# A change to a kernel

A Trainium2 kernel in Tile for eight cores. Each change is traced through the code before it is run; then its result is given, and at the end why.

## The inputs

From the reference program:

~~~python
D_MODEL = 1024
BATCH = 1
SEQ = 1024
DEPTH = 1
ATT_HEADS = 8
ATT_HEAD_DIM = 64
ATT_WIDTH = ATT_HEADS * ATT_HEAD_DIM
Q_BLOCK = 128
FORGET_BIAS_CENTER = 2.0
GM_GROUPS = 4
GM_GROUP_DIM = 128
GM_WIDTH = GM_GROUPS * GM_GROUP_DIM
GM_CHUNK = 128
PEER_HEADS = 8
PEER_KEY_DIM = 256
PEER_HALF = PEER_KEY_DIM // 2
N_KEYS = 128
N_EXPERTS = N_KEYS * N_KEYS
PEER_TOPK = 16
PEER_TOK_BLOCK = 128
IN_COLS = 3 * ATT_WIDTH + ATT_HEADS + 2 * GM_WIDTH + 2 * D_MODEL
SPLIT_POINTS = (ATT_WIDTH, 2 * ATT_WIDTH, 3 * ATT_WIDTH, 3 * ATT_WIDTH + ATT_HEADS,
                3 * ATT_WIDTH + ATT_HEADS + 2 * GM_WIDTH,
                3 * ATT_WIDTH + ATT_HEADS + 2 * GM_WIDTH + D_MODEL)
EPS = 1e-6
kernel_name = "fox_gmlp_peer_adaln_hybrid"
_drawn_inputs = setup_float32
def setup_float32(seed: int = 0) -> dict:
    key = jax.random.key(0)
    ks = jax.random.split(key, 20)
    nrm = jax.random.normal
    L, D = DEPTH, D_MODEL
    return {
        "x": nrm(ks[0], (BATCH, SEQ, D), jnp.float32),
        "c": nrm(ks[1], (BATCH, D), jnp.float32),
        "w_mod": nrm(ks[2], (L, D, 6 * D), jnp.float32) * (0.5 * D ** -0.5),
        "b_mod": nrm(ks[3], (L, 6 * D), jnp.float32) * 0.02,
        "norm1_g": 1.0 + 0.05 * nrm(ks[4], (L, D), jnp.float32),
        "w_in": nrm(ks[5], (L, D, IN_COLS), jnp.float32) * D ** -0.5,
        "b_forget": FORGET_BIAS_CENTER + 0.5 * nrm(ks[6], (L, ATT_HEADS), jnp.float32),
        "ln_v_g": 1.0 + 0.05 * nrm(ks[7], (L, GM_WIDTH), jnp.float32),
        "w_spatial": nrm(ks[8], (L, GM_GROUPS, GM_CHUNK, GM_CHUNK), jnp.float32) * GM_CHUNK ** -0.5,
        "b_spatial": 1.0 + 0.1 * nrm(ks[9], (L, GM_GROUPS, GM_CHUNK), jnp.float32),
        "w_branch_a": nrm(ks[10], (L, ATT_WIDTH, D), jnp.float32) * ATT_WIDTH ** -0.5,
        "w_branch_b": nrm(ks[11], (L, GM_WIDTH, D), jnp.float32) * GM_WIDTH ** -0.5,
        "w_out": nrm(ks[12], (L, D, D), jnp.float32) * D ** -0.5,
        "norm2_g": 1.0 + 0.05 * nrm(ks[13], (L, D), jnp.float32),
        "w_query": nrm(ks[14], (L, D, PEER_HEADS * PEER_KEY_DIM), jnp.float32) * D ** -0.5,
        "sub_keys": nrm(ks[15], (L, PEER_HEADS, 2, N_KEYS, PEER_HALF), jnp.float32) * PEER_HALF ** -0.5,
        "expert_u": nrm(ks[16], (L, N_EXPERTS, D), jnp.float32) * D ** -0.5,
        "expert_v": nrm(ks[17], (L, N_EXPERTS, D), jnp.float32) * PEER_HEADS ** -0.5,
        "final_g": 1.0 + 0.05 * nrm(ks[18], (D,), jnp.float32),
    }
def setup_float32(seed=0):
    import zlib
    import numpy as np
    out = dict(_drawn_inputs(seed))
    spreads = {}
    factors = {'b_mod': 3.358,
     'norm1_g': 4.522,
     'b_forget': 2.716,
     'ln_v_g': 8.0,
     'b_spatial': 4.318,
     'norm2_g': 14.066}
    for name, (base, spread) in spreads.items():
        noise = np.random.default_rng([zlib.crc32(name.encode()), seed]).standard_normal(out[name].shape)
        drawn = base * np.exp(spread * noise) if base else spread * noise
        out[name] = __import__('jax').numpy.asarray(drawn.astype(out[name].dtype))
    for name, factor in factors.items():
        out[name] = (out[name] * factor).astype(out[name].dtype)
    return out
def setup_inputs():
    return {k: jnp.asarray(v).astype(jnp.bfloat16) for k, v in setup_float32(0).items()}
~~~

## The kernel

This version passes the check below. Parts that the changes do not touch are left out, as marked.

~~~python
import numpy as np
import ml_dtypes
import concourse.bass as bass
from concourse import mybir
AF = mybir.ActivationFunctionType
OP = mybir.AluOpType
AX = mybir.AxisListType
F32 = mybir.dt.float32
BF16 = mybir.dt.bfloat16
I32 = mybir.dt.int32
U16 = mybir.dt.uint16
PS = bass.MemoryType.PSUM
GROUPS = [list(range(8))]
EPS = 1e-6
CORES = ("core_a", "core_b", "hbm")
TC = 16
def input_shard_spec():
    return {
        "w_mod": (None, None, CORES),
        "b_mod": (None, CORES),
        "b_forget": (None, CORES),
        "expert_u": (None, CORES, None),
        "expert_v": (None, CORES, None),
    }
def _consts():
    bf = ml_dtypes.bfloat16
    ident = np.eye(128, dtype=np.float32)
    tri = np.triu(np.ones((128, 128), np.float32))
# ... lines 29 to 34 left out
    iota = np.tile(np.arange(128, dtype=np.int32), (128, 1))
    iob = np.repeat(np.arange(128, dtype=np.float32), TC)[None, :]
    return dict(
        identb=ident.astype(bf), identf=ident, tri=tri, neg=neg.astype(bf), negt=neg.T.astype(bf),
        mask=mask, iota=iota, iob=iob.astype(bf),
    )
def kernel(tc, ins, outs):
    nc = tc.nc
    out = outs[0]
    V, A, T, G, S = nc.vector, nc.scalar, nc.tensor, nc.gpsimd, nc.sync
    KB = 1024
    pid = nc.sync.partition_id()
    cd = {k: nc.inline_tensor(np.ascontiguousarray(v), name="k_" + k) for k, v in _consts().items()}
    with (
        tc.tile_pool(name="m", bufs=1) as m,
        tc.tile_pool(name="sm", bufs=1) as sm,
        tc.tile_pool(name="psum", bufs=1, space=PS) as psum,
    ):
        def at(kb, shape, dt, name, bufs=1):
            return m.tile(shape, dt, name=name, tag=name, offset=int(kb * KB), bufs=bufs)
        def ps1(shape, dt=F32, name="ps1"):
            return psum.tile(shape, dt, name=name, tag="b1", bufs=4)
        def ps2(shape, dt=F32, name="ps2"):
            return psum.tile(shape, dt, name=name, tag="b2", bufs=2)
        identb = sm.tile([128, 128], BF16, name="identb")
        identf = sm.tile([128, 128], F32, name="identf")
        iota = sm.tile([128, 128], I32, name="iota")
        mod_cols = sm.tile([128, 48], F32, name="mod_cols")
        ng = sm.tile([128, 2, 8], BF16, name="ng")
        mhalf = sm.tile([128, 1], F32, name="mhalf")
        epst = sm.tile([128, 1], F32, name="epst")
        c_sb = sm.tile([128, 8], BF16, name="c_sb")
        bfor = sm.tile([128, 1], BF16, name="bfor")
        mask8 = sm.tile([112, 8], F32, name="mask8")
        tiles = (tc, ins, out, nc, pid, cd, at, ps1, ps2, m, sm)
        with tc.manual_schedule():
            _body(*tiles, identb, identf, iota, mod_cols, ng, mhalf, epst, c_sb, bfor, mask8)
def _body(tc, ins, out, nc, pid, cd, at, ps1, ps2, m, sm, identb, identf, iota, mod_cols, ng, mhalf, epst, c_sb, bfor,
          mask8):
    V, A, T, G, S = nc.vector, nc.scalar, nc.tensor, nc.gpsimd, nc.sync
    KB = 1024
    A.preload_act_table_set("natural_log_exp_and_others")
    S.dma_start(out=c_sb[:], in_=ins["c"][0, :].rearrange("(p k) -> p k", p=128))
    w_mod = at(90, [128, 8, 768], BF16, "w_mod")
    wmd = ins["w_mod"][0].rearrange("(p k) m -> p k m", p=128)
    S.dma_start(out=w_mod[:, 0:4], in_=wmd[:, 0:4])
    S.dma_start(out=w_mod[:, 4:8], in_=wmd[:, 4:8])
    b_mod = at(50, [1, 768], BF16, "b_mod")
    S.dma_start(out=b_mod[:], in_=ins["b_mod"][:, :])
    S.dma_start(out=identb[:], in_=cd["identb"][:, :])
    def ring(name):
        return m.tile([128, 1024], BF16, name=name, tag="ring", offset=122 * KB, bufs=8)
# ... lines 87 to 89 left out
    def xload(b):
        xt = ring("xt")
        S.dma_start(out=xt[:], in_=ins["x"][0, b * 128:(b + 1) * 128, :])
        xs.append(xt)
    def wload(c0, c1, src):
        S.dma_start(out=wall[:, :, c0:c1], in_=w_in[:, :, bass.ds(src, c1 - c0)])
# ... lines 96 to 105 left out
        A.dma_start(out=ng[:, w, :], in_=ins[nm][0, :].rearrange("(k p) -> p k", p=128))
    A.dma_start(out=bfor[:], in_=ins["b_forget"][0:1, 0:1].broadcast_to([128, 1]))
    A.dma_start(out=identf[:], in_=cd["identf"][:, :])
    tri = at(6, [128, 128], F32, "tri")
    neg = at(4, [128, 128], BF16, "neg")
    negt = at(4.25, [128, 128], BF16, "negt")
    lng = at(6.5, [128, 512], BF16, "lng")
    wsp = at(7.5, [128, 4, 128], BF16, "wsp")
    bsp = at(8.5, [128, 4, 128], BF16, "bsp")
    kn = at(10, [128, 16, 128], BF16, "kn")
    S.dma_start(out=mask8[:], in_=cd["mask"][:, :])
    S.dma_start(out=tri[:], in_=cd["tri"][:, :])
    S.dma_start(out=neg[:], in_=cd["neg"][:, :])
    S.dma_start(out=negt[:], in_=cd["negt"][:, :])
    wload(321, 449, pid * 128 + 2568)
    wload(449, 577, pid * 128 + 3592)
    S.dma_start(out=wsp[:], in_=ins["w_spatial"][0].rearrange("g t s -> t g s"))
    S.dma_start(out=lng[:], in_=ins["ln_v_g"][0:1, :].broadcast_to([128, 512]))
    S.dma_start(out=bsp[:], in_=ins["b_spatial"][0:1].broadcast_to([128, 4, 128]))
    S.dma_start(out=kn[:], in_=ins["sub_keys"][0].rearrange("h p (a j) d -> (h p a) j d", j=16))
    V.memset(mhalf[:], -0.5)
    V.memset(epst[:], EPS)
    qT = at(186.5, [112, 1024], BF16, "qT")
    kT = at(188.5, [112, 1024], BF16, "kT")
    vb = at(199.75, [128, 8, 65], BF16, "vb")
    one = sm.tile([128, 128], F32, name="one")
    lf = sm.tile([128, 9], F32, name="lf")
    cp = sm.tile([128, 88], BF16, name="cp")
    mp = sm.tile([128, 112], BF16, name="mp")
# ... lines 135 to 142 left out
    sc = sm.tile([128, 8], F32, name="sc")
    sil = sm.tile([128, 8], BF16, name="sil")
# ... lines 145 to 153 left out
    for j in range(2):
        V.tensor_tensor(mrow[:, j * 384:(j + 1) * 384], pms[j][:], b_mod[:, j * 384:(j + 1) * 384], OP.add)
    mod8 = at(56, [8, 768], F32, "mod8")
    with tc.collective(replica_groups=GROUPS, shared_outs=[mod8[:]], sems=1) as cc:
        inc = cc.remote_dma_broadcast_einops(
            mod8[:], mrow[:], remote_sem=cc.sems[0], repeat="R p f -> S (R p) f")
        cc.wait_inc(cc.sems[0], inc, acquire=[mod8[:]])
    wb = at(138, [128, 4, 1024], BF16, "wb")
    S.dma_start(out=wb[:], in_=ins["w_branch_b"][0].rearrange("(k p) m -> p k m", p=128))
    wa = at(90, [128, 4, 1024], BF16, "wa")
    S.dma_start(out=wa[:], in_=ins["w_branch_a"][0].rearrange("(k p) m -> p k m", p=128))
    x_own = at(180.5, [128, 1024], BF16, "x_own")
    S.dma_start(out=x_own[:], in_=ins["x"][0, bass.ds(pid * 128, 128), :])
    wo = at(106, [128, 8, 1024], BF16, "wo")
    S.dma_start(out=wo[:], in_=ins["w_out"][0].rearrange("(k p) m -> p k m", p=128))
    mdram = nc.dram_tensor("mod_scratch", [8, 768], F32)
    mflat = mdram[:, :].rearrange("r f -> (r f)")
    S.dma_start(out=mdram[:, :], in_=mod8[:])
    xT = at(74, [128, 8, 1024], BF16, "xT")
    ssq = sm.tile([128, 8], F32, name="ssq")
    rst = sm.tile([128, 8], F32, name="rst")
    a1 = sm.tile([128, 8], F32, name="a1")
    a2 = sm.tile([128, 8], F32, name="a2")
    shb = sm.tile([128, 8, 2], BF16, name="shb")
# ... lines 178 to 196 left out
    rhl = sm.tile([128, 8, 2], BF16, name="rhl")
    V.tensor_copy(rhl[:, :, 0], rst[:])
    V.tensor_tensor(rhl[:, :, 1], rst[:], rhl[:, :, 0], OP.subtract)
    V.scalar_tensor_tensor(a2[:], mod_cols[:, 32:40], 1.0, ng[:, 1, :], OP.add, OP.mult)
    for k in range(8):
        A.activation(wm[:, k, 193:321], wall[:, k, 193:321], AF.Copy, scale=a1[:, k:k + 1])
    for k in range(8):
        G.tensor_scalar(wm[:, k, 321:577], wall[:, k, 321:577], a1[:, k:k + 1], None, OP.mult)
    pbv = ps1([128, 65], name="pbv")
    for k in range(8):
        for w in range(2):
            T.matmul(pbv[:], shb[:, k, w:w + 1].broadcast_to([128, 128]), wall[:, k, 128:193],
                     start=k + w == 0, stop=k + w == 8)
    pbq = ps1([128, 2], name="pbq")
    for k in range(8):
        T.matmul(pbq[:], wall[:, k, 0:128], shb[:, k, :], start=k == 0, stop=k == 7)
    vbias = sm.tile([128, 65], F32, name="vbias")
    biasq = sm.tile([128, 1], F32, name="biasq")
    bias3 = sm.tile([128, 3], F32, name="bias3")
    bq8 = sm.tile([128, 1], F32, name="bq8")
    fbias = sm.tile([128, 1], F32, name="fbias")
# ... lines 218 to 231 left out
    def qkmm(h):
        pq = ps1([128, 512], name="pq")
        for k in range(8):
            T.matmul(pq[:], wm[:, k, 0:128], xT[:, k, h * 512:(h + 1) * 512], start=k == 0, stop=k == 7)
        pqs.append(pq)
    qkmm(0)
    vt = at(195, [128, 8, 65], F32, "vt")
    fl = sm.tile([128, 8], F32, name="fl")
    nab = sm.tile([128, 8], F32, name="nab")
    lex = sm.tile([128, 8], F32, name="lex")
# ... lines 242 to 255 left out
    def qk_evac(h):
        hs = slice(h * 512, (h + 1) * 512)
        qk = at(170.5, [128, 512], F32, "qk", bufs=2)
        V.tensor_tensor(qk[:], pqs[h][:], rb[:, hs], OP.mult)
        A.activation(qT[0:64, hs], qk[0:64, :], AF.Identity, scale=0.125, bias=bq8[0:64, :])
        A.activation(kT[0:64, hs], qk[64:128, :], AF.Identity, bias=biasq[64:128, :])
    zs = at(164.5, [128, 8, 128], BF16, "zs")
    zg = at(166.5, [128, 8, 2, 128], BF16, "zg")
    def zmm(n, h):
        pz = ps1([128, 512], name="pz")
        for k in range(8):
            T.matmul(pz[:], wm[:, k, 193 + n * 128:321 + n * 128], xT[:, k, h * 512:(h + 1) * 512],
                     start=k == 0, stop=k == 7)
        return pz
    zts = {}
    def zcopy(h, pz):
        zts[h] = at(66 + 2 * h, [128, 512], F32, "zt0%d" % h)
        A.copy(zts[h][:], pz[:])
    def zevac(n, h, pz):
        zt = at(70, [128, 512], F32, "zt", bufs=2)
        V.tensor_tensor(zt[:], pz[:], rb[:, h * 512:(h + 1) * 512], OP.mult)
        A.activation(zg[:, h * 4:(h + 1) * 4, n - 1, :], zt[:].rearrange("p (b t) -> p b t", b=4), AF.Identity,
                     bias=bias3[:, n:n + 1])
    r1 = sm.tile([128, 8], F32, name="r1")
    r2 = sm.tile([128, 8], F32, name="r2")
    V.tensor_copy(cp[:, 64:72], pc[:])
    V.tensor_tensor(r1[:], pc[:], cp[:, 64:72], OP.subtract)
    V.tensor_copy(cp[:, 72:80], r1[:])
    V.tensor_tensor(r2[:], r1[:], cp[:, 72:80], OP.subtract)
    V.tensor_copy(cp[:, 80:88], r2[:])
    qk_evac(0)
    pz00 = zmm(0, 0)
    pct = ps1([88, 128], BF16, name="pct")
    T.transpose(pct[:], cp[:], identb[:])
    def cumrows(hf):
        ms = slice(4 * hf, 4 * hf + 4)
        V.tensor_tensor(kT[64:88, hf * 512:(hf + 1) * 512].rearrange("p (b k) -> p b k", b=4),
                        pct[64:88, :].unsqueeze(1).broadcast_to([24, 4, 128]),
                        mask8[64:88, ms].unsqueeze(2).broadcast_to([24, 4, 128]), OP.mult)
    cumrows(0)
    pbc = ps1([128, 3, 2], name="pbc")
    for n, c0 in enumerate((193, 321, 449)):
        for k in range(8):
            T.matmul(pbc[:, n, :], wall[:, k, c0:c0 + 128], shb[:, k, :], start=k == 0, stop=k == 7)
    qk_evac(1)
    V.tensor_reduce(bias3[:], pbc[:], AX.X, OP.add)
    mxs = sm.tile([128, 8], F32, name="mxs")
    mres = sm.tile([128, 8], F32, name="mres")
    pT = at(190.5, [128, 36, 128], BF16, "pT")
    off = {}
    o = 0
    for hf in range(2):
        for j in range(4 * hf + 4):
            off[hf, j] = o
            o += hf * 4 + 4 - max(j, hf * 4)
    def smm(i):
        n = (i + 1) * 128
        sp = ps2([128, 1024], name="sp")
        for c0 in range(0, n, 512):
            c1 = min(n, c0 + 512)
            last = c1 == n
            T.matmul(sp[:, c0:c1], qT[0:88, i * 128:n], kT[0:88, c0:c1], start=True, stop=not last)
            if last:
                T.matmul(sp[:, i * 128:n], identb[:], neg[:], start=False, stop=True)
        return sp
    def smx(i, sp):
        V.tensor_reduce(mxs[:, i:i + 1], sp[:, 0:(i + 1) * 128], AX.X, OP.max, negate=True)
    def mparts(hf):
        ms = slice(4 * hf, 4 * hf + 4)
        V.tensor_copy(mp[:, 96 + 4 * hf:100 + 4 * hf], mxs[:, ms])
        V.tensor_tensor(mres[:, ms], mxs[:, ms], mp[:, 96 + 4 * hf:100 + 4 * hf], OP.subtract)
        V.tensor_copy(mp[:, 104 + 4 * hf:108 + 4 * hf], mres[:, ms])
        pmt = ps1([112, 128], BF16, name="pmt")
        T.transpose(pmt[:], mp[:], identb[:])
        return pmt
    def mrows(hf, pmt):
        V.tensor_tensor(qT[96:112, hf * 512:hf * 512 + 512].rearrange("p (b k) -> p b k", b=4),
                        pmt[96:112, :].unsqueeze(1).broadcast_to([16, 4, 128]),
                        mask8[96:112, 4 * hf:4 * hf + 4].unsqueeze(2).broadcast_to([16, 4, 128]), OP.mult)
    def pexp(hf, j):
        q0 = max(j * 128, hf * 512)
        n = hf * 512 + 512 - q0
        st_ = ps1([128, 512], name="st_")
        diag = j >= 4 * hf
        T.matmul(st_[:, 0:n], kT[:, j * 128:(j + 1) * 128], qT[:, q0:q0 + n], start=True, stop=not diag)
        if diag:
            T.matmul(st_[:, 0:128], identb[:], negt[:], start=False, stop=True)
        o = off[hf, j]
        A.activation(pT[:, o:o + n // 128, :], st_[:, 0:n].rearrange("p (b q) -> p b q", q=128), AF.Exp)
    yT = at(151, [128, 1024], BF16, "yT")
    def pvy(hf):
        py = ps1([128, 4, 128], name="py")
        for i in range(4 * hf, 4 * hf + 4):
            for j in range(i + 1):
                T.matmul(py[:, i % 4, 0:65], pT[:, off[hf, j] + i - max(j, 4 * hf), :], vb[:, j, :],
                         start=j == 0, stop=j == i)
        return py
    def yout(hf, py):
        rs = sm.tile([128, 4], F32, name="rs", tag="rs", bufs=2)
        ysc = at(153, [128, 4, 2, 64], BF16, "ysc", bufs=2)
        V.reciprocal(rs[:], py[:, :, 64])
        V.tensor_tensor(ysc[:], py[:, :, 0:64].unsqueeze(2).broadcast_to([128, 4, 2, 64]),
                        rs[:].unsqueeze(2).unsqueeze(3).broadcast_to([128, 4, 2, 64]), OP.mult)
        pyt = ps1([128, 4, 128], BF16, name="pyt")
        for i in range(4):
            T.transpose(pyt[:, i, :], ysc[:, i].rearrange("t w d -> t (w d)"), identb[:])
        return V.tensor_copy(yT[:, hf * 512:(hf + 1) * 512].rearrange("p (b q) -> p b q", b=4), pyt[:])
    zr = at(170.5, [128, 8, 128], BF16, "zr")
    zgr = at(172.5, [128, 8, 2, 128], BF16, "zgr")
    ya = at(102, [128, 8, 128], BF16, "ya")
    yp = at(104, [128, 4, 128], BF16, "yp")
    zcopy(0, pz00)
    A.preload_act_table_set("exp_and_others")
    for i in range(4):
        smx(i, smm(i))
    pz01 = zmm(0, 1)
    zcopy(1, pz01)
    cumrows(1)
    pmt = mparts(0)
    smx(4, smm(4))
    mrows(0, pmt)
    sp = smm(5)
    for j in range(4):
        pexp(0, j)
    smx(5, sp)
    smx(6, smm(6))
    smx(7, smm(7))
    pyA = pvy(0)
    pmt = mparts(1)
    mrows(1, pmt)
    for h in range(2):
        V.tensor_tensor(zts[h][:], zts[h][:], rb[:, h * 512:(h + 1) * 512], OP.mult)
    for j in range(4):
        pexp(1, j)
    pz10 = zmm(1, 0)
    for j in range(4, 8):
        pexp(1, j)
    yout(0, pyA)
    pyB = pvy(1)
    y_done = yout(1, pyB)
    for h in range(2):
        A.activation(zs[:, h * 4:(h + 1) * 4, :], zts[h][:].rearrange("p (b t) -> p b t", b=4), AF.Gelu_apprx_tanh,
                     bias=bias3[:, 0:1])
    zevac(1, 0, pz10)
    for n, h in ((1, 1), (2, 0), (2, 1)):
        pz = zmm(n, h)
        zevac(n, h, pz)
    rv = sm.tile([128, 1], F32, name="rv")
    with tc.collective(replica_groups=GROUPS, shared_outs=[zr[:], zgr[:], ya[:]], sems=3) as cc:
        inc1 = cc.remote_dma_broadcast_einops(
            ya[:], yT[:], remote_sem=cc.sems[1], rearrange="R p (S t) -> S p R t")
        inc0 = cc.remote_dma_broadcast_einops(
            zr[:], zs[:].rearrange("p r t -> p (r t)"), remote_sem=cc.sems[0], rearrange="R p (S f) -> S p R f")
        cc.wait_inc(cc.sems[0], inc0, acquire=[zr[:]])
        inc2 = cc.remote_dma_broadcast_einops(
            zgr[:].rearrange("p r n t -> p r (n t)"), zg[:].rearrange("p r n t -> p (r n t)"),
            remote_sem=cc.sems[2], rearrange="R p (S f) -> S p R f")
        cc.wait_inc(cc.sems[1], inc1, acquire=[ya[:]])
        cc.wait_inc(cc.sems[2], inc2, acquire=[zgr[:]])
    keysT = at(0, [128, 16, 128], BF16, "keysT")
    def keys_tr(l8):
        pk = ps1([128, 8, 128], BF16, name="pk")
        for n in range(8):
            T.transpose(pk[:, n, :], kn[:, l8 * 8 + n, :], identb[:])
        A.copy(keysT[:].rearrange("d l (a j) -> d j l a", j=16)[:, l8 * 8:l8 * 8 + 8],
               pk[:].rearrange("d j (l a) -> d j l a", a=8))
    g1row = at(176.5, [128, 1024], F32, "g1row")
    S.dma_start(out=g1row[:], in_=mflat[2048:3072].unsqueeze(0).broadcast_to([128, 1024]))
    V.tensor_scalar(g1row[:], g1row[:], 0.5, None, OP.mult)
    wsT = at(157.5, [128, 4, 128], BF16, "wsT")
    pw = ps1([128, 4, 128], BF16, name="pw")
    for g in range(4):
        T.transpose(pw[:, g, :], wsp[:, g, :], identb[:])
    V.tensor_tensor(wsT[:], pw[:], tri[:].unsqueeze(1).broadcast_to([128, 4, 128]), OP.mult)
    keys_tr(0)
    keys_tr(1)
    uT = at(10, [128, 8, 2048], BF16, "uT")
    uns = {}
    def uload(e):
        uns[e] = ring("un")
        return S.dma_start(out=uns[e][:], in_=ins["expert_u"][0, e * 128:(e + 1) * 128, :])
    def after(late, early):
        tc.add_manual_dep(late.ins, early.ins.name, mybir.DependencyInfo(
            mybir.DependencyClass.Sync, mybir.DependencyReason.DATA), reason="issue order of loads and exchanges")
    def utr(e, eng):
        pu = ps1([128, 8, 128], BF16, name="pu")
        for k in range(8):
            T.transpose(pu[:, k, :], uns[e][:, k * 128:(k + 1) * 128], identb[:])
        if eng is A:
            A.copy(uT[:, :, e * 128:(e + 1) * 128], pu[:])
        else:
            V.tensor_copy(uT[:, :, e * 128:(e + 1) * 128], pu[:])
    for e in range(8):
        d = uload(e)
        if e == 4:
            after(d, y_done)
    wqs = []
    wqd = ins["w_query"][0].rearrange("(k p) m -> p k m", p=128)
    for n in range(4):
        w = at(42 + 8 * n, [128, 2, 2048], BF16, "wq%d" % n)
        S.dma_start(out=w[:], in_=wqd[:, 2 * n:2 * n + 2])
        wqs.append(w)
    pvv = ps1([128, 4, 128], BF16, name="pvv")
    for g in range(4):
        T.transpose(pvv[:, g, :], zr[:, 4 + g, :], identb[:])
    for e in range(2):
        utr(e, A)
    st = sm.tile([128, 6], F32, name="st")
    mv = sm.tile([128, 2], F32, name="mv")
    vl = at(146, [128, 512], F32, "vl")
    vl2 = at(148, [128, 512], BF16, "vl2")
    V.bn_stats(st[:], pvv[:].rearrange("p g t -> p (g t)"))
    V.bn_aggr(mv[:], st[:])
    V.tensor_scalar(rv[:], mv[:, 1:2], EPS, None, OP.add)
    G.tensor_tensor(rv[:], rv[:], mhalf[:], OP.pow)
    V.tensor_scalar(vl[:], pvv[:].rearrange("p g t -> p (g t)"), mv[:, 0:1], rv[:], OP.subtract, OP.mult)
    V.tensor_tensor(vl2[:], vl[:], lng[:], OP.mult)
    gt = at(160.5, [128, 8, 2, 128], F32, "gt")
    for n in range(2):
        A.activation(gt[:, :, n, :], zgr[:, :, n, :], AF.Tanh, scale=0.5)
    pmx = ps1([128, 4, 128], name="pmx")
    for g in range(4):
        T.matmul(pmx[:, g, :], vl2[:, g * 128:(g + 1) * 128], wsT[:, g, :], start=True, stop=True)
    ybf = at(158.5, [128, 4, 128], F32, "ybf")
    ybT = at(149, [128, 4, 128], BF16, "ybT")
    V.tensor_tensor(ybf[:], pmx[:], bsp[:], OP.add)
    V.tensor_tensor(ybT[:], ybf[:], zr[:, 0:4, :], OP.mult)
    ma = at(186.5, [128, 8, 128], F32, "ma")
    mb = at(182.5, [128, 8, 128], F32, "mb")
    mgT = at(190.5, [128, 8, 128], BF16, "mgT")
    for w in range(2):
        V.tensor_copy(yp[64 * w:64 * w + 64], ya[64 * w:64 * w + 64].rearrange("p (n w) t -> p n w t", w=2)[:, :, w, :])
    pa = ps2([128, 8, 128], name="pa")
    for n in range(8):
        for k in range(4):
            T.matmul(pa[:, n, :], wa[:, k, n * 128:(n + 1) * 128], yp[:, k, :], start=k == 0, stop=k == 3)
    pb = ps2([128, 8, 128], name="pb")
    for n in range(8):
        for k in range(4):
            T.matmul(pb[:, n, :], wb[:, k, n * 128:(n + 1) * 128], ybT[:, k, :], start=k == 0, stop=k == 3)
    V.scalar_tensor_tensor(ma[:], gt[:, :, 0, :], 1.0, pa[:], OP.add, OP.mult)
    for n in range(0, 8, 4):
        V.scalar_tensor_tensor(mb[:, n:n + 4], gt[:, n:n + 4, 1, :], 1.0, pb[:, n:n + 4], OP.add, OP.mult)
        V.tensor_tensor(mgT[:, n:n + 4], ma[:, n:n + 4], mb[:, n:n + 4], OP.add)
    for e in range(2, 4):
        utr(e, A)
    for e in range(8, 12):
        uload(e)
    h2T = at(4, [128, 8, 128], BF16, "h2T")
    x1 = at(6, [128, 1024], F32, "x1")
    ss2 = sm.tile([128, 2], F32, name="ss2")
    rs2 = sm.tile([128, 1], F32, name="rs2")
    t1 = at(192.5, [128, 1024], F32, "t1")
    for h in range(2):
        hs = slice(h * 512, (h + 1) * 512)
        po = ps1([128, 512], name="po")
        for k in range(8):
            T.matmul(po[:], mgT[:, k, :], wo[:, k, hs], start=k == 0, stop=k == 7)
        V.tensor_tensor(t1[:, hs], po[:], g1row[:, hs], OP.mult)
        V.tensor_tensor(x1[:, hs], t1[:, hs], x_own[:, hs], OP.add)
        jk = at(164.5, [128, 512], BF16, "jk")
        A.activation(jk[:], x1[:, hs], AF.Square, accum_out=ss2[:, h:h + 1])
    for e in range(4, 10):
        utr(e, A)
        if e < 8:
            uload(e + 8)
    S.dma_start(out=iota[:], in_=cd["iota"][:, :])
    iob = at(186.5, [128, 128, TC], BF16, "iob")
    S.dma_start(out=iob[:].rearrange("p i t -> p (i t)"), in_=cd["iob"][0:1, :].broadcast_to([128, 128 * TC]))
    V.tensor_tensor(rs2[:], ss2[:, 0:1], ss2[:, 1:2], OP.add)
    V.tensor_scalar(rs2[:], rs2[:], 1.0 / 1024, EPS, OP.mult, OP.add)
    G.tensor_tensor(rs2[:], rs2[:], mhalf[:], OP.pow)
    xn2 = at(197, [128, 1024], BF16, "xn2")
    V.tensor_scalar(xn2[:], x1[:], rs2[:], None, OP.mult)
# ... lines 530 to 538 left out
    with tc.collective(replica_groups=GROUPS, shared_outs=[h2all[:]], sems=1) as cc:
        inc = cc.remote_dma_broadcast_einops(
            h2all[:].rearrange("p r k t -> p r (k t)"), h2T[:].rearrange("p k t -> p (k t)"),
            remote_sem=cc.sems[0], repeat="R p f -> S p R f")
        cc.wait_inc(cc.sems[0], inc, acquire=[h2all[:]])
    act = at(90, [128, 16, 8, 128], BF16, "act")
    units = [(e, th) for th in range(2) for e in range(16)]
    def unit(n):
        for e, th in units[:n]:
            pe = ps1([128, 4, 128], name="pe")
            for k in range(8):
                T.matmul(pe[:], uT[:, k, e * 128:(e + 1) * 128], h2all[:, th * 4:(th + 1) * 4, k, :],
                         start=k == 0, stop=k == 7)
            A.activation(act[:, e, th * 4:(th + 1) * 4, :], pe[:], AF.Gelu_apprx_tanh)
        del units[:n]
    top = at(190.5, [128, 16, 16], F32, "top")
    qhl = {}
    def query(l4):
        pq2 = ps1([128, 4, 128], name="pq2")
        for n in range(4):
            l = l4 * 4 + n
            for k in range(8):
                T.matmul(pq2[:, n, :], wqs[k // 2][:, k % 2, l * 128:(l + 1) * 128], h2T[:, k, :], start=k == 0, stop=k == 7)
        qh = at(162.5, [128, 4, 128], BF16, "qh", bufs=4)
        ql = at(166.5, [128, 4, 128], BF16, "ql", bufs=4)
        A.copy(qh[:], pq2[:])
        V.tensor_tensor(ql[:], pq2[:], qh[:], OP.subtract)
        qhl[l4] = qh, ql
    def score(l8):
        sk = at(170.5, [128, 8, 128], F32, "sk", bufs=2)
        psc = ps2([128, 8, 128], name="psc")
        for n in range(8):
            qh, ql = qhl[(l8 * 8 + n) // 4]
            T.matmul(psc[:, n, :], qh[:, n % 4, :], keysT[:, l8 * 8 + n, :], start=True, stop=False)
            T.matmul(psc[:, n, :], ql[:, n % 4, :], keysT[:, l8 * 8 + n, :], start=False, stop=True)
        V.scalar_tensor_tensor(sk[:].bitcast(I32), psc[:].bitcast(I32), -128,
                               iota[:].unsqueeze(1).broadcast_to([128, 8, 128]), OP.bitwise_and, OP.bitwise_or)
        return sk
    def topk(l8, sk):
        ls = range(8)
        for n in ls:
            V.max(top[:, l8 * 8 + n, 0:8], sk[:, n, :])
        for n in ls:
            V.match_replace(sk[:, n, :], top[:, l8 * 8 + n, 0:8], sk[:, n, :], -3e38)
        for n in ls:
            V.max(top[:, l8 * 8 + n, 8:16], sk[:, n, :])
# ... lines 585 to 587 left out
    s1 = score(1)
    topk(0, s0)
    topk(1, s1)
    for e in range(10, 16):
        utr(e, A)
    unit(8)
    top4 = top[:].rearrange("t (h p) a -> t h p a", p=2)
    it = at(191.5, [128, 16, 16], I32, "it")
    it4 = it[:].rearrange("t (h p) a -> t h p a", p=2)
# ... lines 597 to 613 left out
    m1 = sm.tile([128, 8, 8], F32, name="m1")
    m2 = sm.tile([128, 8, 8], F32, name="m2")
# ... lines 616 to 628 left out
    zz = sm.tile([128, 8], F32, name="zz")
# ... lines 630 to 665 left out
    for ch in range(2):
# ... lines 667 to 679 left out
        with tc.collective(replica_groups=GROUPS, shared_outs=[grecv[:, ch]], sems=1) as cc:
            inc = cc.remote_dma_broadcast_einops(
                grecv[:, ch].rearrange("p r i t -> p r (i t)"),
                gsend[:, ch].rearrange("p i t -> p (i t)"),
                remote_sem=cc.sems[0], rearrange="R p (S f) -> S p R f")
            cc.wait_inc(cc.sems[0], inc, acquire=[grecv[:, ch]])
    for r in range(8):
        if r == 4:
# ... lines 688 to 693 left out
        S.dma_start(out=vv1[:, n * 4:n * 4 + 4], in_=vsrc[:, n * 4:n * 4 + 4, 512:1024])
    g2row = at(170.5, [128, 1024], F32, "g2row")
    fgrow = at(174.5, [128, 1024], BF16, "fgrow")
    t2s = at(178.5, [128, 1024], F32, "t2s")
    yo = at(182.5, [128, 1024], BF16, "yo")
    sqj = at(184.5, [128, 512], BF16, "sqj")
    S.dma_start(out=g2row[:], in_=mflat[5120:6144].unsqueeze(0).broadcast_to([128, 1024]))
    S.dma_start(out=fgrow[:], in_=ins["final_g"][:].unsqueeze(0).broadcast_to([128, 1024]))
    ss3 = sm.tile([128, 3], F32, name="ss3")
    rs3 = sm.tile([128, 1], F32, name="rs3")
    chunks = ((0, 512, 26, 186.5), (512, 384, 34, 194.5), (896, 128, 40, 42))
    recvs = [at(kb, [128, 8, dn], BF16, "recv%d" % c) for c, (d0, dn, _, kb) in enumerate(chunks)]
    with tc.collective(replica_groups=GROUPS, shared_outs=[q[:] for q in recvs], sems=3) as cc:
        for c, (d0, dn, pkb, _) in enumerate(chunks):
            vvd, v0 = (vv0, d0) if d0 < 512 else (vv1, d0 - 512)
            part = at(pkb, [128, 8, dn], BF16, "part%d" % c)
            for r in range(8):
                po2 = ps1([128, dn], name="po2")
                for e in range(16):
                    T.matmul(po2[:], act[:, e, r, :], vvd[:, e, v0:v0 + dn], start=e == 0, stop=e == 15)
                A.copy(part[:, r, :], po2[:])
            inc = cc.remote_dma_broadcast_einops(
                recvs[c][:], part[:].rearrange("p s d -> p (s d)"), remote_sem=cc.sems[c],
                rearrange="R p (S d) -> S p R d")
            cc.wait_inc(cc.sems[c], inc, acquire=[recvs[c][:]])
            cs = slice(d0, d0 + dn)
            red = at(176.5, [128, dn], F32, "red%d" % c)
            V.tensor_reduce(red[:], recvs[c][:].rearrange("p r d -> p d r"), AX.X, OP.add)
            V.tensor_tensor(t2s[:, cs], red[:], g2row[:, cs], OP.mult)
            V.tensor_tensor(x1[:, cs], x1[:, cs], t2s[:, cs], OP.add)
            A.activation(sqj[:, 0:dn], x1[:, cs], AF.Square, accum_out=ss3[:, c:c + 1])
            V.tensor_tensor(t2s[:, cs], x1[:, cs], fgrow[:, cs], OP.mult)
    V.tensor_reduce(rs3[:], ss3[:], AX.X, OP.add)
    V.tensor_scalar(rs3[:], rs3[:], 1.0 / 1024, EPS, OP.mult, OP.add)
    G.tensor_tensor(rs3[:], rs3[:], mhalf[:], OP.pow)
    yas = [at(74 + 4 * n, [128, 8, 256], BF16, "yall%d" % n) for n in range(4)]
    V.tensor_scalar(yo[:, 0:256], t2s[:, 0:256], rs3[:], None, OP.mult)
    A.activation(yo[:, 256:512], t2s[:, 256:512], AF.Copy, scale=rs3[:])
    V.tensor_scalar(yo[:, 512:1024], t2s[:, 512:1024], rs3[:], None, OP.mult)
    with tc.collective(replica_groups=GROUPS, shared_outs=[y[:] for y in yas], sems=4) as cc:
# ... lines 734 to 736 left out
        for n in range(4):
            cc.wait_inc(cc.sems[n], incs[n], acquire=[yas[n][:]])
    for n in range(4):
        S.dma_start(out=out[0].rearrange("(r p) d -> p r d", p=128)[:, :, n * 256:(n + 1) * 256], in_=yas[n][:])
~~~

## The check

Each version is built for the chip and then run in the instruction-level simulator with its race detector on. The run must end, and the outputs must be finite and agree with the reference within bounds. A version can fail by a data race, a semaphore race, a deadlock, NaN or inf, wrong values, a read of memory that it has not written, or a refusal by the build. The simulator fills memory that was never written with NaN and refuses most reads of bytes that still belong to an earlier tile. Tile gives a tile its slot at its first write; tiles of one tag take their slots in the order in which the code first writes them, while other ready work may be reordered; a deadlock over slots is found when the kernel is built.

## Change 1, to the kernel above

~~~diff
--- before.py
+++ after.py
@@ -112,7 +112,6 @@
     lng = at(6.5, [128, 512], BF16, "lng")
     wsp = at(7.5, [128, 4, 128], BF16, "wsp")
     bsp = at(8.5, [128, 4, 128], BF16, "bsp")
-    kn = at(10, [128, 16, 128], BF16, "kn")
     S.dma_start(out=mask8[:], in_=cd["mask"][:, :])
     S.dma_start(out=tri[:], in_=cd["tri"][:, :])
     S.dma_start(out=neg[:], in_=cd["neg"][:, :])
@@ -122,7 +121,6 @@
     S.dma_start(out=wsp[:], in_=ins["w_spatial"][0].rearrange("g t s -> t g s"))
     S.dma_start(out=lng[:], in_=ins["ln_v_g"][0:1, :].broadcast_to([128, 512]))
     S.dma_start(out=bsp[:], in_=ins["b_spatial"][0:1].broadcast_to([128, 4, 128]))
-    S.dma_start(out=kn[:], in_=ins["sub_keys"][0].rearrange("h p (a j) d -> (h p a) j d", j=16))
     V.memset(mhalf[:], -0.5)
     V.memset(epst[:], EPS)
     qT = at(186.5, [112, 1024], BF16, "qT")
@@ -158,17 +156,6 @@
         inc = cc.remote_dma_broadcast_einops(
             mod8[:], mrow[:], remote_sem=cc.sems[0], repeat="R p f -> S (R p) f")
         cc.wait_inc(cc.sems[0], inc, acquire=[mod8[:]])
-    wb = at(138, [128, 4, 1024], BF16, "wb")
-    S.dma_start(out=wb[:], in_=ins["w_branch_b"][0].rearrange("(k p) m -> p k m", p=128))
-    wa = at(90, [128, 4, 1024], BF16, "wa")
-    S.dma_start(out=wa[:], in_=ins["w_branch_a"][0].rearrange("(k p) m -> p k m", p=128))
-    x_own = at(180.5, [128, 1024], BF16, "x_own")
-    S.dma_start(out=x_own[:], in_=ins["x"][0, bass.ds(pid * 128, 128), :])
-    wo = at(106, [128, 8, 1024], BF16, "wo")
-    S.dma_start(out=wo[:], in_=ins["w_out"][0].rearrange("(k p) m -> p k m", p=128))
-    mdram = nc.dram_tensor("mod_scratch", [8, 768], F32)
-    mflat = mdram[:, :].rearrange("r f -> (r f)")
-    S.dma_start(out=mdram[:, :], in_=mod8[:])
     xT = at(74, [128, 8, 1024], BF16, "xT")
     ssq = sm.tile([128, 8], F32, name="ssq")
     rst = sm.tile([128, 8], F32, name="rst")
@@ -202,6 +189,48 @@
         A.activation(wm[:, k, 193:321], wall[:, k, 193:321], AF.Copy, scale=a1[:, k:k + 1])
     for k in range(8):
         G.tensor_scalar(wm[:, k, 321:577], wall[:, k, 321:577], a1[:, k:k + 1], None, OP.mult)
+    keysT = at(0, [128, 16, 128], BF16, "keysT")
+    def keys_tr(l8):
+        pk = ps1([128, 8, 128], BF16, name="pk")
+        for n in range(8):
+            T.transpose(pk[:, n, :], kn[:, l8 * 8 + n, :], identb[:])
+        A.copy(keysT[:].rearrange("d l (a j) -> d j l a", j=16)[:, l8 * 8:l8 * 8 + 8],
+               pk[:].rearrange("d j (l a) -> d j l a", a=8))
+    uT = at(10, [128, 8, 2048], BF16, "uT")
+    uns = {}
+    def uload(e):
+        uns[e] = ring("un")
+        return S.dma_start(out=uns[e][:], in_=ins["expert_u"][0, e * 128:(e + 1) * 128, :])
+    def after(late, early):
+        tc.add_manual_dep(late.ins, early.ins.name, mybir.DependencyInfo(
+            mybir.DependencyClass.Sync, mybir.DependencyReason.DATA), reason="issue order of loads and exchanges")
+    def utr(e, eng, big=False):
+        pu = (ps2 if big else ps1)([128, 8, 128], BF16, name="pu")
+        for k in range(8):
+            T.transpose(pu[:, k, :], uns[e][:, k * 128:(k + 1) * 128], identb[:])
+        if eng is A:
+            A.copy(uT[:, :, e * 128:(e + 1) * 128], pu[:])
+        elif eng is V:
+            V.tensor_copy(uT[:, :, e * 128:(e + 1) * 128], pu[:])
+        else:
+            return pu
+    kn = at(98, [128, 16, 128], BF16, "kn")
+    S.dma_start(out=kn[:], in_=ins["sub_keys"][0].rearrange("h p (a j) d -> (h p a) j d", j=16))
+    for e in range(8):
+        uload(e)
+    wb = at(138, [128, 4, 1024], BF16, "wb")
+    S.dma_start(out=wb[:], in_=ins["w_branch_b"][0].rearrange("(k p) m -> p k m", p=128))
+    wa = at(90, [128, 4, 1024], BF16, "wa")
+    S.dma_start(out=wa[:], in_=ins["w_branch_a"][0].rearrange("(k p) m -> p k m", p=128))
+    x_own = at(180.5, [128, 1024], BF16, "x_own")
+    S.dma_start(out=x_own[:], in_=ins["x"][0, bass.ds(pid * 128, 128), :])
+    wo = at(106, [128, 8, 1024], BF16, "wo")
+    S.dma_start(out=wo[:], in_=ins["w_out"][0].rearrange("(k p) m -> p k m", p=128))
+    mdram = nc.dram_tensor("mod_scratch", [8, 768], F32)
+    mflat = mdram[:, :].rearrange("r f -> (r f)")
+    S.dma_start(out=mdram[:, :], in_=mod8[:])
+    g1row = at(176.5, [128, 1024], F32, "g1row")
+    S.dma_start(out=g1row[:], in_=mflat[2048:3072].unsqueeze(0).broadcast_to([128, 1024]))
     pbv = ps1([128, 65], name="pbv")
     for k in range(8):
         for w in range(2):
@@ -260,7 +289,7 @@
         A.activation(qT[0:64, hs], qk[0:64, :], AF.Identity, scale=0.125, bias=bq8[0:64, :])
         A.activation(kT[0:64, hs], qk[64:128, :], AF.Identity, bias=biasq[64:128, :])
     zs = at(164.5, [128, 8, 128], BF16, "zs")
-    zg = at(166.5, [128, 8, 2, 128], BF16, "zg")
+    zgs = [at(166.5 + 2 * n, [128, 8, 128], BF16, "zg%d" % n) for n in range(2)]
     def zmm(n, h):
         pz = ps1([128, 512], name="pz")
         for k in range(8):
@@ -274,7 +303,7 @@
     def zevac(n, h, pz):
         zt = at(70, [128, 512], F32, "zt", bufs=2)
         V.tensor_tensor(zt[:], pz[:], rb[:, h * 512:(h + 1) * 512], OP.mult)
-        A.activation(zg[:, h * 4:(h + 1) * 4, n - 1, :], zt[:].rearrange("p (b t) -> p b t", b=4), AF.Identity,
+        return A.activation(zgs[n - 1][:, h * 4:(h + 1) * 4, :], zt[:].rearrange("p (b t) -> p b t", b=4), AF.Identity,
                      bias=bias3[:, n:n + 1])
     r1 = sm.tile([128, 8], F32, name="r1")
     r2 = sm.tile([128, 8], F32, name="r2")
@@ -284,7 +313,6 @@
     V.tensor_tensor(r2[:], r1[:], cp[:, 72:80], OP.subtract)
     V.tensor_copy(cp[:, 80:88], r2[:])
     qk_evac(0)
-    pz00 = zmm(0, 0)
     pct = ps1([88, 128], BF16, name="pct")
     T.transpose(pct[:], cp[:], identb[:])
     def cumrows(hf):
@@ -293,11 +321,13 @@
                         pct[64:88, :].unsqueeze(1).broadcast_to([24, 4, 128]),
                         mask8[64:88, ms].unsqueeze(2).broadcast_to([24, 4, 128]), OP.mult)
     cumrows(0)
+    pz00 = zmm(0, 0)
     pbc = ps1([128, 3, 2], name="pbc")
     for n, c0 in enumerate((193, 321, 449)):
         for k in range(8):
             T.matmul(pbc[:, n, :], wall[:, k, c0:c0 + 128], shb[:, k, :], start=k == 0, stop=k == 7)
     qk_evac(1)
+    cumrows(1)
     V.tensor_reduce(bias3[:], pbc[:], AX.X, OP.add)
     mxs = sm.tile([128, 8], F32, name="mxs")
     mres = sm.tile([128, 8], F32, name="mres")
@@ -361,118 +391,100 @@
             T.transpose(pyt[:, i, :], ysc[:, i].rearrange("t w d -> t (w d)"), identb[:])
         return V.tensor_copy(yT[:, hf * 512:(hf + 1) * 512].rearrange("p (b q) -> p b q", b=4), pyt[:])
     zr = at(170.5, [128, 8, 128], BF16, "zr")
-    zgr = at(172.5, [128, 8, 2, 128], BF16, "zgr")
+    zgr = [at(172.5 + 2 * n, [128, 8, 128], BF16, "zgr%d" % n) for n in range(2)]
     ya = at(102, [128, 8, 128], BF16, "ya")
     yp = at(104, [128, 4, 128], BF16, "yp")
     zcopy(0, pz00)
     A.preload_act_table_set("exp_and_others")
     for i in range(4):
         smx(i, smm(i))
+    sp4, sp5 = smm(4), smm(5)
+    pmt = mparts(0)
+    smx(4, sp4)
+    mrows(0, pmt)
+    smx(5, sp5)
+    smx(6, smm(6))
+    for j in range(4):
+        pexp(0, j)
+    smx(7, smm(7))
     pz01 = zmm(0, 1)
     zcopy(1, pz01)
-    cumrows(1)
-    pmt = mparts(0)
-    smx(4, smm(4))
-    mrows(0, pmt)
-    sp = smm(5)
-    for j in range(4):
-        pexp(0, j)
-    smx(5, sp)
-    smx(6, smm(6))
-    smx(7, smm(7))
     pyA = pvy(0)
+    pus = [utr(0, None, True), utr(1, None, True)]
     pmt = mparts(1)
     mrows(1, pmt)
+    for j in range(4):
+        pexp(1, j)
+    for e in range(2):
+        V.tensor_copy(uT[:, :, e * 128:(e + 1) * 128], pus[e][:])
+    utr(2, V, True)
     for h in range(2):
         V.tensor_tensor(zts[h][:], zts[h][:], rb[:, h * 512:(h + 1) * 512], OP.mult)
-    for j in range(4):
-        pexp(1, j)
-    pz10 = zmm(1, 0)
     for j in range(4, 8):
         pexp(1, j)
+    utr(3, V, True)
     yout(0, pyA)
     pyB = pvy(1)
     y_done = yout(1, pyB)
     for h in range(2):
         A.activation(zs[:, h * 4:(h + 1) * 4, :], zts[h][:].rearrange("p (b t) -> p b t", b=4), AF.Gelu_apprx_tanh,
                      bias=bias3[:, 0:1])
-    zevac(1, 0, pz10)
-    for n, h in ((1, 1), (2, 0), (2, 1)):
-        pz = zmm(n, h)
-        zevac(n, h, pz)
-    rv = sm.tile([128, 1], F32, name="rv")
-    with tc.collective(replica_groups=GROUPS, shared_outs=[zr[:], zgr[:], ya[:]], sems=3) as cc:
-        inc1 = cc.remote_dma_broadcast_einops(
-            ya[:], yT[:], remote_sem=cc.sems[1], rearrange="R p (S t) -> S p R t")
-        inc0 = cc.remote_dma_broadcast_einops(
-            zr[:], zs[:].rearrange("p r t -> p (r t)"), remote_sem=cc.sems[0], rearrange="R p (S f) -> S p R f")
-        cc.wait_inc(cc.sems[0], inc0, acquire=[zr[:]])
-        inc2 = cc.remote_dma_broadcast_einops(
-            zgr[:].rearrange("p r n t -> p r (n t)"), zg[:].rearrange("p r n t -> p (r n t)"),
-            remote_sem=cc.sems[2], rearrange="R p (S f) -> S p R f")
-        cc.wait_inc(cc.sems[1], inc1, acquire=[ya[:]])
-        cc.wait_inc(cc.sems[2], inc2, acquire=[zgr[:]])
-    keysT = at(0, [128, 16, 128], BF16, "keysT")
-    def keys_tr(l8):
-        pk = ps1([128, 8, 128], BF16, name="pk")
-        for n in range(8):
-            T.transpose(pk[:, n, :], kn[:, l8 * 8 + n, :], identb[:])
-        A.copy(keysT[:].rearrange("d l (a j) -> d j l a", j=16)[:, l8 * 8:l8 * 8 + 8],
-               pk[:].rearrange("d j (l a) -> d j l a", a=8))
-    g1row = at(176.5, [128, 1024], F32, "g1row")
-    S.dma_start(out=g1row[:], in_=mflat[2048:3072].unsqueeze(0).broadcast_to([128, 1024]))
     V.tensor_scalar(g1row[:], g1row[:], 0.5, None, OP.mult)
-    wsT = at(157.5, [128, 4, 128], BF16, "wsT")
-    pw = ps1([128, 4, 128], BF16, name="pw")
-    for g in range(4):
-        T.transpose(pw[:, g, :], wsp[:, g, :], identb[:])
-    V.tensor_tensor(wsT[:], pw[:], tri[:].unsqueeze(1).broadcast_to([128, 4, 128]), OP.mult)
-    keys_tr(0)
-    keys_tr(1)
-    uT = at(10, [128, 8, 2048], BF16, "uT")
-    uns = {}
-    def uload(e):
-        uns[e] = ring("un")
-        return S.dma_start(out=uns[e][:], in_=ins["expert_u"][0, e * 128:(e + 1) * 128, :])
-    def after(late, early):
-        tc.add_manual_dep(late.ins, early.ins.name, mybir.DependencyInfo(
-            mybir.DependencyClass.Sync, mybir.DependencyReason.DATA), reason="issue order of loads and exchanges")
-    def utr(e, eng):
-        pu = ps1([128, 8, 128], BF16, name="pu")
-        for k in range(8):
-            T.transpose(pu[:, k, :], uns[e][:, k * 128:(k + 1) * 128], identb[:])
-        if eng is A:
-            A.copy(uT[:, :, e * 128:(e + 1) * 128], pu[:])
-        else:
-            V.tensor_copy(uT[:, :, e * 128:(e + 1) * 128], pu[:])
-    for e in range(8):
+    for e in range(8, 12):
         d = uload(e)
-        if e == 4:
+        if e == 8:
             after(d, y_done)
     wqs = []
     wqd = ins["w_query"][0].rearrange("(k p) m -> p k m", p=128)
-    for n in range(4):
+    def wqload(n):
         w = at(42 + 8 * n, [128, 2, 2048], BF16, "wq%d" % n)
-        S.dma_start(out=w[:], in_=wqd[:, 2 * n:2 * n + 2])
         wqs.append(w)
-    pvv = ps1([128, 4, 128], BF16, name="pvv")
-    for g in range(4):
-        T.transpose(pvv[:, g, :], zr[:, 4 + g, :], identb[:])
-    for e in range(2):
-        utr(e, A)
+        return S.dma_start(out=w[:], in_=wqd[:, 2 * n:2 * n + 2])
+    wqload(0)
+    rv = sm.tile([128, 1], F32, name="rv")
     st = sm.tile([128, 6], F32, name="st")
     mv = sm.tile([128, 2], F32, name="mv")
     vl = at(146, [128, 512], F32, "vl")
     vl2 = at(148, [128, 512], BF16, "vl2")
-    V.bn_stats(st[:], pvv[:].rearrange("p g t -> p (g t)"))
-    V.bn_aggr(mv[:], st[:])
-    V.tensor_scalar(rv[:], mv[:, 1:2], EPS, None, OP.add)
-    G.tensor_tensor(rv[:], rv[:], mhalf[:], OP.pow)
-    V.tensor_scalar(vl[:], pvv[:].rearrange("p g t -> p (g t)"), mv[:, 0:1], rv[:], OP.subtract, OP.mult)
-    V.tensor_tensor(vl2[:], vl[:], lng[:], OP.mult)
-    gt = at(160.5, [128, 8, 2, 128], F32, "gt")
+    wsT = at(105, [128, 4, 128], BF16, "wsT")
+    a2a = "R p (S f) -> S p R f"
+    with tc.collective(replica_groups=GROUPS, shared_outs=[zr[:], ya[:], zgr[0][:], zgr[1][:]], sems=4) as cc:
+        inc1 = cc.remote_dma_broadcast_einops(ya[:], yT[:], remote_sem=cc.sems[1], rearrange=a2a)
+        inc0 = cc.remote_dma_broadcast_einops(
+            zr[:], zs[:].rearrange("p r t -> p (r t)"), remote_sem=cc.sems[0], rearrange=a2a)
+        cc.wait_inc(cc.sems[0], inc0, acquire=[zr[:]])
+        zevac(1, 0, zmm(1, 0))
+        pw = ps1([128, 4, 128], BF16, name="pw")
+        for g in range(4):
+            T.transpose(pw[:, g, :], wsp[:, g, :], identb[:])
+        V.tensor_tensor(wsT[:], pw[:], tri[:].unsqueeze(1).broadcast_to([128, 4, 128]), OP.mult)
+        zevac(1, 1, zmm(1, 1))
+        inc2 = cc.remote_dma_broadcast_einops(
+            zgr[0][:], zgs[0][:].rearrange("p r t -> p (r t)"), remote_sem=cc.sems[2], rearrange=a2a)
+        pvv = ps1([128, 4, 128], BF16, name="pvv")
+        for g in range(4):
+            T.transpose(pvv[:, g, :], zr[:, 4 + g, :], identb[:])
+        V.bn_stats(st[:], pvv[:].rearrange("p g t -> p (g t)"))
+        V.bn_aggr(mv[:], st[:])
+        V.tensor_scalar(rv[:], mv[:, 1:2], EPS, None, OP.add)
+        G.tensor_tensor(rv[:], rv[:], mhalf[:], OP.pow)
+        zevac(2, 0, zmm(2, 0))
+        V.tensor_scalar(vl[:], pvv[:].rearrange("p g t -> p (g t)"), mv[:, 0:1], rv[:], OP.subtract, OP.mult)
+        V.tensor_tensor(vl2[:], vl[:], lng[:], OP.mult)
+        g_done = zevac(2, 1, zmm(2, 1))
+        cc.wait_inc(cc.sems[1], inc1, acquire=[ya[:]])
+        inc3 = cc.remote_dma_broadcast_einops(
+            zgr[1][:], zgs[1][:].rearrange("p r t -> p (r t)"), remote_sem=cc.sems[3], rearrange=a2a)
+        cc.wait_inc(cc.sems[2], inc2, acquire=[zgr[0][:]])
+        cc.wait_inc(cc.sems[3], inc3, acquire=[zgr[1][:]])
+    after(wqload(1), g_done)
+    wqload(2)
+    wqload(3)
+    for w in range(2):
+        V.tensor_copy(yp[64 * w:64 * w + 64], ya[64 * w:64 * w + 64].rearrange("p (n w) t -> p n w t", w=2)[:, :, w, :])
+    gts = [at(160.5 + 4 * n, [128, 8, 128], F32, "gt%d" % n) for n in range(2)]
     for n in range(2):
-        A.activation(gt[:, :, n, :], zgr[:, :, n, :], AF.Tanh, scale=0.5)
+        A.activation(gts[n][:], zgr[n][:], AF.Tanh, scale=0.5)
     pmx = ps1([128, 4, 128], name="pmx")
     for g in range(4):
         T.matmul(pmx[:, g, :], vl2[:, g * 128:(g + 1) * 128], wsT[:, g, :], start=True, stop=True)
@@ -483,8 +495,6 @@
     ma = at(186.5, [128, 8, 128], F32, "ma")
     mb = at(182.5, [128, 8, 128], F32, "mb")
     mgT = at(190.5, [128, 8, 128], BF16, "mgT")
-    for w in range(2):
-        V.tensor_copy(yp[64 * w:64 * w + 64], ya[64 * w:64 * w + 64].rearrange("p (n w) t -> p n w t", w=2)[:, :, w, :])
     pa = ps2([128, 8, 128], name="pa")
     for n in range(8):
         for k in range(4):
@@ -493,14 +503,11 @@
     for n in range(8):
         for k in range(4):
             T.matmul(pb[:, n, :], wb[:, k, n * 128:(n + 1) * 128], ybT[:, k, :], start=k == 0, stop=k == 3)
-    V.scalar_tensor_tensor(ma[:], gt[:, :, 0, :], 1.0, pa[:], OP.add, OP.mult)
+    V.scalar_tensor_tensor(ma[:], gts[0][:], 1.0, pa[:], OP.add, OP.mult)
     for n in range(0, 8, 4):
-        V.scalar_tensor_tensor(mb[:, n:n + 4], gt[:, n:n + 4, 1, :], 1.0, pb[:, n:n + 4], OP.add, OP.mult)
+        V.scalar_tensor_tensor(mb[:, n:n + 4], gts[1][:, n:n + 4, :], 1.0, pb[:, n:n + 4], OP.add, OP.mult)
         V.tensor_tensor(mgT[:, n:n + 4], ma[:, n:n + 4], mb[:, n:n + 4], OP.add)
-    for e in range(2, 4):
-        utr(e, A)
-    for e in range(8, 12):
-        uload(e)
+    utr(4, A)
     h2T = at(4, [128, 8, 128], BF16, "h2T")
     x1 = at(6, [128, 1024], F32, "x1")
     ss2 = sm.tile([128, 2], F32, name="ss2")
@@ -515,10 +522,12 @@
         V.tensor_tensor(x1[:, hs], t1[:, hs], x_own[:, hs], OP.add)
         jk = at(164.5, [128, 512], BF16, "jk")
         A.activation(jk[:], x1[:, hs], AF.Square, accum_out=ss2[:, h:h + 1])
-    for e in range(4, 10):
-        utr(e, A)
-        if e < 8:
-            uload(e + 8)
+    keys_tr(0)
+    keys_tr(1)
+    utr(5, A)
+    utr(6, A, True)
+    for e in range(12, 15):
+        uload(e)
     S.dma_start(out=iota[:], in_=cd["iota"][:, :])
     iob = at(186.5, [128, 128, TC], BF16, "iob")
     S.dma_start(out=iob[:].rearrange("p i t -> p (i t)"), in_=cd["iob"][0:1, :].broadcast_to([128, 128 * TC]))
@@ -588,9 +597,11 @@
     s1 = score(1)
     topk(0, s0)
     topk(1, s1)
-    for e in range(10, 16):
-        utr(e, A)
-    unit(8)
+    utr(7, A)
+    uload(15)
+    for n in range(8):
+        utr(8 + n, A)
+        unit(1)
     top4 = top[:].rearrange("t (h p) a -> t h p a", p=2)
     it = at(191.5, [128, 16, 16], I32, "it")
     it4 = it[:].rearrange("t (h p) a -> t h p a", p=2)
@@ -703,6 +714,15 @@
     rs3 = sm.tile([128, 1], F32, name="rs3")
     chunks = ((0, 512, 26, 186.5), (512, 384, 34, 194.5), (896, 128, 40, 42))
     recvs = [at(kb, [128, 8, dn], BF16, "recv%d" % c) for c, (d0, dn, _, kb) in enumerate(chunks)]
+    reds = [at(kb, [128, dn], F32, "red%d" % c) for c, (dn, kb) in enumerate(((512, 176.5), (384, 44), (128, 46)))]
+    def resid(c):
+        d0, dn = chunks[c][:2]
+        cs = slice(d0, d0 + dn)
+        V.tensor_reduce(reds[c][:], recvs[c][:].rearrange("p r d -> p d r"), AX.X, OP.add)
+        V.tensor_tensor(t2s[:, cs], reds[c][:], g2row[:, cs], OP.mult)
+        V.tensor_tensor(x1[:, cs], x1[:, cs], t2s[:, cs], OP.add)
+        A.activation(sqj[:, 0:dn], x1[:, cs], AF.Square, accum_out=ss3[:, c:c + 1])
+        V.tensor_tensor(t2s[:, cs], x1[:, cs], fgrow[:, cs], OP.mult)
     with tc.collective(replica_groups=GROUPS, shared_outs=[q[:] for q in recvs], sems=3) as cc:
         for c, (d0, dn, pkb, _) in enumerate(chunks):
             vvd, v0 = (vv0, d0) if d0 < 512 else (vv1, d0 - 512)
@@ -716,13 +736,9 @@
                 recvs[c][:], part[:].rearrange("p s d -> p (s d)"), remote_sem=cc.sems[c],
                 rearrange="R p (S d) -> S p R d")
             cc.wait_inc(cc.sems[c], inc, acquire=[recvs[c][:]])
-            cs = slice(d0, d0 + dn)
-            red = at(176.5, [128, dn], F32, "red%d" % c)
-            V.tensor_reduce(red[:], recvs[c][:].rearrange("p r d -> p d r"), AX.X, OP.add)
-            V.tensor_tensor(t2s[:, cs], red[:], g2row[:, cs], OP.mult)
-            V.tensor_tensor(x1[:, cs], x1[:, cs], t2s[:, cs], OP.add)
-            A.activation(sqj[:, 0:dn], x1[:, cs], AF.Square, accum_out=ss3[:, c:c + 1])
-            V.tensor_tensor(t2s[:, cs], x1[:, cs], fgrow[:, cs], OP.mult)
+            if c:
+                resid(c - 1)
+        resid(2)
     V.tensor_reduce(rs3[:], ss3[:], AX.X, OP.add)
     V.tensor_scalar(rs3[:], rs3[:], 1.0 / 1024, EPS, OP.mult, OP.add)
     G.tensor_tensor(rs3[:], rs3[:], mhalf[:], OP.pow)
~~~

### Trace

**Step 1. Hunks in order.**
- `kn` leaves 10 KiB for 98 and loads later.
- `wb`, `wa`, `x_own`, `wo`, `mdram` and the `mod8` store move below the `wm` scaling. `keys_tr`, `uT`, `uload` and `utr` are defined there. Loads `uload(0..7)` and `g1row` join them.
- `zg` and `zgr` become two tiles each.
- `pct` precedes `pz00`; `cumrows(1)` moves up.
- Attention is reordered. `utr(0..3)` run early through tag `b2`.
- The exchange gets 4 semaphores and holds the remaining gate matmuls, `wsT` (now at 105) and the normalisation.
- Ring loads, `keys_tr`, `utr(4..15)` and `unit` are re-spaced. `gt` is split.
- The tail uses `reds` and a delayed `resid`.

**Step 2. Is `kn` at 98 free?** It is 16*128*2 = 4096 B, so 98..102. `w_mod` is 8*768*2 = 12 KiB, 90..102, and its reader (the `pms` matmuls) precedes the `mrow` adds. `wa` takes 90..98, `ya` 102..104, `yp` 104..105, `wsT` 105..106 and `wo` 106..122. These are adjacent and disjoint. `act` at 90..122 is first written in `unit(1)`, after `keys_tr(1)`, the `wsT` matmuls and the `wo` matmuls. The `kn` name is bound before `keys_tr` is called. Closed.

**Step 3. Ring, 8 slots at 122..138.** The eight `xt` tiles come first, then un0..un7 reuse their slots. un8..11 need un0..3 released: `utr(0..3)` are printed before `for e in range(8, 12)`. un12..14 need un4..6: `utr(4, A)`, `utr(5, A)` and `utr(6, A, True)` precede them. un15 needs un7: `utr(7, A)` is directly before `uload(15)`. No load waits for a later transpose. The readers of `xt` are left out, but `rst`, derived from the row sums, is already used above the loads.

**Step 4. `uT` written early.** Its span is 10..42. `kn` no longer lies there. Could `wm`, still read by `zmm(1, 0)`, lie there and close a cycle? Its placement is left out. `wsT` was moved away from 157.5, where it used to be written after the last `zmm`; that is consistent with `wm` being elsewhere than 10..42, but proves nothing. `wall`'s last printed read is `pbc`, before `utr(0)`. No printed line gives a conflict.

**Step 5. `mod8` stored later.** `mod8` holds 56..59. The tiles printed between its old and new readers do not cover that span. `mflat` is now bound late; its printed uses, `g1row` and `g2row`, follow the binding. The `mod_cols` lines are left out; 48 columns equal 6 transposes of an [8,128] block, which does not require `mflat`. `g1row` reads DRAM just after its write on one queue. The Trainium skill says two DMAs on one queue are not ordered, so a completion wait is required. Both name the same `mdram` tensor, so the dependency that Tile derives from accesses supplies it; the same write and read were already dependent in the earlier version on that one queue.

**Step 6. `g1row` at 176.5..180.5 early.** `qk` is 170.5..174.5, `zr` 170.5..172.5, `zgr` 172.5..176.5 and `x_own` 180.5..182.5. All are disjoint from it.

**Step 7. Tag `b1`, 4 slots.** `pct` and `pz00` swap places. `pct` is last read by `cumrows(1)`, now before `bias3`, so it is freed earlier. `kT[64:88, 512:1024]` is written before `smm(4)` reads it. With `pyA` held until `yout(0, pyA)`, three slots serve `pmt` and the eight `st_`, each freed by `mrows(1)` or `A.activation`. Inside the exchange the order is pz10, pw, pz11, pvv, pz20, pz21. With `pvv` held until `vl`, pz20 and pz21 take slots freed by the `zevac(1, 0)` multiply and the `wsT` multiply, both ahead on Vector.

**Step 8. Tag `b2`, 2 slots of two banks.** `smm(4)` and `smm(5)` wait for `smx(2)` and `smx(3)`, both earlier on Vector. `smm(6)` waits for `smx(4)`, which follows `mparts(0)`; its PE transpose precedes `smm(6)`. `pus` takes both slots after `smx(6)` and `smx(7)`. The two copies free them before `utr(2, V, True)` and `utr(3, V, True)`. `pa` follows. Total banks: 4 + 2*2 = 8.

**Step 9. Softmax rows.** `mparts(0)` needs mxs 0..3, present after four `smx`. `mrows(0)` precedes every `pexp(0, j)`. `mparts(1)` comes after `smx(7)`, and `mrows(1)` before `pexp(1, j)`. The transpose reads all 112 columns of `mp`; any initial fill is in left-out lines and is not altered.

**Step 10. Exchange.** Each `inc` pairs with its own semaphore: ya 1, zr 0, zgr0 2, zgr1 3. `zr` is read by `pvv` after its wait; `yp` and the `Tanh` reads follow theirs. `zgs[0]` is written by both `zevac(1, h)` before inc2, and `zgs[1]` before inc3. Could GpSimd's `rv` power stall the chain? It needs `pvv`, from `zr`, sent before. Vector's `vl` waits for it, and the `zevac(2, 1)` multiply follows `vl`; nothing earlier depends on that. No cycle appears. The rearrange "R p (S f)" on `yT` gives 8*128, the same shape as before.

**Step 11. `gts` over senders.** `gts[1]` at 164.5..168.5 overlaps `zs` and `zgs[0]`. The sends are tracked readers of those tiles, and `gts` comes after the collective closes. `vl`, `vl2` and `ybT` at 146..150 miss `wb` (138..146) and `yT` (151..153).

**Step 12. Query weights.** wq0 goes to 42..50 before the gates finish. wq1..3 follow `g_done`, an activation returned by the altered `zevac`. wq2 and wq3 cover 58..74, including `zts` and `zt`, whose last reads end at `g_done` or earlier.

**Step 13. Experts.** `unit(1)` on trip n takes e = n (0..7), while `utr` has reached 8+n. The remaining units come after e = 15. The three left-out lines before `s1` hold `s0`; nothing printed puts a `unit` there.

**Step 14. Tail.** `recv2` is 42..44, `red1` 44..45.5 and `red2` 46..46.5. `red0` is 176.5..178.5 and `t2s` starts at 178.5. `red1` is first written after the last `po2` matmul, so even a weight tile there is finished. `resid(0)`, `resid(1)` and `resid(2)` each run after the wait on their receive tile, and `ss3` gets all three columns before `rs3`.

**Step 15. Weighing.** No printed line yields a fault. The riskiest new access is the early write of `uT`; `kn` at 98 and the `pbc` reads ahead of `utr(0)` close the printed part. The residual doubt is the hidden placement of `wm` and of other scratch tiles. The forecast is a pass.

Verdict before the run: it passes the check (chance of passing: 72 in 100).

### Result

The version passed the check.

## Why change 1 passed

A near version deadlocked:

~~~text
concourse.bass_interp.DeadlockException: Deadlock detected!
Tile uT_363 (needed by I-729, InstTensorCopy from kernel.py::419) is waiting for a slot of tag 'uT' (without tag= or offset=, a tile's tag is its name) of pool 'm' (bufs=1); live tiles on the bytes of that tag's free slots: kn_157.
Tile pu_731 (needed by I-732, InstMatmult from kernel.py::212) is waiting for a slot of tag 'b2' of pool 'psum' (bufs=2); all of that tag's slots are held by pu_693, pu_702.
If the tiles on a line above must be live at the same time, raise bufs= for their tag or give some of them another tag.
[cut]
~~~

From that version to this one (the hunks that bear on the fault; one other is left out):

~~~diff
--- before.py
+++ after.py
@@ -113,5 +113,4 @@
     wsp = at(7.5, [128, 4, 128], BF16, "wsp")
     bsp = at(8.5, [128, 4, 128], BF16, "bsp")
-    kn = at(10, [128, 16, 128], BF16, "kn")
     S.dma_start(out=mask8[:], in_=cd["mask"][:, :])
     S.dma_start(out=tri[:], in_=cd["tri"][:, :])
@@ -123,5 +122,4 @@
     S.dma_start(out=lng[:], in_=ins["ln_v_g"][0:1, :].broadcast_to([128, 512]))
     S.dma_start(out=bsp[:], in_=ins["b_spatial"][0:1].broadcast_to([128, 4, 128]))
-    S.dma_start(out=kn[:], in_=ins["sub_keys"][0].rearrange("h p (a j) d -> (h p a) j d", j=16))
     V.memset(mhalf[:], -0.5)
     V.memset(epst[:], EPS)
@@ -217,4 +215,6 @@
         else:
             return pu
+    kn = at(98, [128, 16, 128], BF16, "kn")
+    S.dma_start(out=kn[:], in_=ins["sub_keys"][0].rearrange("h p (a j) d -> (h p a) j d", j=16))
     for e in range(8):
         uload(e)
~~~

The easiest place to break was the early first write of `uT`, which spans 10..42 KiB (8*2048*2 B).

In the near version `kn = at(10, [128, 16, 128], BF16, "kn")` occupied 10..14 KiB inside that span. `V.tensor_copy(uT[:, :, e * 128:(e + 1) * 128], pus[e][:])` therefore had to wait until `kn` was released. Its readers, `keys_tr(0)` and `keys_tr(1)`, are printed far later on TensorE, behind `utr(2, V, True)`. That transpose needed a `b2` slot, and both were held by tiles that only the two blocked copies free.

The message names two waits of this ring; the third, through `keys_tr`, is read from the code: `uT_363` blocked by `kn_157`, and `pu_731` blocked by `pu_693` and `pu_702`, which are likely `utr(0, None, True)` and `utr(1, None, True)`. The deciding rule, shown by the message, is that a tile waits for live tiles on its bytes.

`kn = at(98, [128, 16, 128], BF16, "kn")` breaks the ring: 98..102 lies outside `uT` and between `wa` (90..98) and `ya` (102..104). The load comes after the printed uses of `w_mod` (90..102), which it replaces. In the kernel before change 1, `kn` also lay at 10, but both `keys_tr` calls preceded `utr(0, A)`, the first writer of `uT`.

The trace in hindsight. The forecast was right. Step 4, with the sum in step 2, decided it: `kn` is off 10..42 before the early copies, and the last step names that access. Step 8 correctly lets the two copies free `b2` before `utr(2, V, True)`, though the ring through `keys_tr` is never spelled out. Step 14's "after the last `po2` matmul" rests on printed order. Steps 2, 3, 4, 5, 9 and 13 lean partly on left-out lines. The pass settles in the simulator the doubt about where `wm` lies; the chip was not run.

To carry over. When a tile's first write is moved earlier, check which live tiles share its bytes and whether their last readers sit, on their engine, behind something that needs the delayed write to finish.
